# A change to a kernel

A Trainium2 kernel in raw Bass. Each change is traced through the code before it is run; then its result is given, and at the end why.

## The inputs

From the reference program:

~~~python
D_MODEL = 1024
BATCH = 1
SEQ = 128
DEPTH = 2
DEC_BATCH = 1
DEC_SEQ = 512
PAST_LEN = 128
GRID_W = 64
EPS = 1e-6
ROPE_BASE = 10000.0
BLOCK = 128
DN_HEADS = 4
DN_DK = 128
DN_DV = 128
DN_CONV = 3
DN_CHUNK = 64
MLA_HEADS = 4
MLA_Q_LORA = 256
MLA_KV_LORA = 128
MLA_NOPE = 64
MLA_ROPE = 32
MLA_V = 64
SWA_HEADS = 4
SWA_KV_HEADS = 2
SWA_HD = 64
WINDOW = 128
D_FF = 4 * D_MODEL
N_MOD = 6
DN_CONV_CH = 2 * DN_HEADS * DN_DK + DN_HEADS * DN_DV
IN_SPLITS = (DN_CONV_CH, DN_HEADS * DN_DV, DN_HEADS, DN_HEADS, DN_HEADS, DN_HEADS,
             MLA_Q_LORA, MLA_KV_LORA, MLA_ROPE,
             SWA_HEADS * SWA_HD, SWA_KV_HEADS * SWA_HD, SWA_KV_HEADS * SWA_HD)
IN_W = sum(IN_SPLITS)
MIX_W = DN_HEADS * DN_DV + MLA_HEADS * MLA_V + SWA_HEADS * SWA_HD
MLA_SCALE = (MLA_NOPE + MLA_ROPE) ** -0.5
SWA_SCALE = SWA_HD ** -0.5
kernel_name = 'hybrid_flow_prefix_step'
~~~

The reference program's inputs, by name, type and shape:

~~~text
x_prompt: float32 [1, 128, 1024]
x_sample: float32 [1, 512, 1024]
state_dn: float32 [1, 2, 2, 4, 128, 128]
cache_mla_ckv: float32 [1, 2, 128, 128]
cache_mla_krope: float32 [1, 2, 128, 32]
cache_swa_k: float32 [1, 2, 128, 2, 64]
cache_swa_v: float32 [1, 2, 128, 2, 64]
c: float32 [1, 1024]
c_ctx: float32 [1024]
ada_w: float32 [2, 1024, 6144]
ada_b: float32 [2, 6144]
norm1_g: float32 [2, 1024]
norm2_g: float32 [2, 1024]
w_in: float32 [2, 1024, 2992]
dn_conv_w: float32 [2, 3, 1536]
dn_a_log: float32 [2, 2, 4]
dn_dt_bias: float32 [2, 2, 4]
dn_norm_g: float32 [2, 128]
mla_q_norm_g: float32 [2, 256]
mla_w_uq: float32 [2, 256, 384]
mla_kv_norm_g: float32 [2, 128]
mla_w_ukv: float32 [2, 128, 512]
swa_sink: float32 [2, 4]
w_out: float32 [2, 1024, 1024]
w_ff1: float32 [2, 1024, 4096]
w_ff2: float32 [2, 4096, 1024]
final_norm_g: float32 [1024]
~~~

## The kernel

This version passes the check below. Parts that the changes do not touch are left out, as marked.

~~~python
from contextlib import ExitStack
import numpy as np
import concourse.bass as bass
from concourse import mybir
F32 = mybir.dt.float32
F32R = mybir.dt.float32r
ALU = mybir.AluOpType
ACT = mybir.ActivationFunctionType
AX = mybir.AxisListType
P = 128
D = 1024
KT = D // P
DEPTH = 2
LAT, CTX = 512, 128
T = LAT + CTX
NB = T // P
LB = LAT // P
PAST = 128
EPS = 1e-6
GRID_W = 64
H = 4
CH = 256
P2W = 244
TMC = 6 * P2W
DFF = 4096
Z0, G0, CQ0, CKV0, KR0, SQ0, SK0, SV0 = 0, 512, 528, 784, 912, 944, 1200, 1328
CQ, CKV, KR = 256, 128, 32
NOPE, MV = 64, 64
QH = NOPE + KR
HD, KVH = 64, 2
MSCALE = float(QH) ** -0.5
SSCALE = float(HD) ** -0.5
CW = 644
C_LAT, C_CTX = 1, 514
CHUNKS = 6 + 6 + 4 + 32
LEVELS = 7
NEG = -1.0e30
K_ID = 0
K_M = K_ID + P
K_TRI = K_M + 2 * LEVELS * P
K_NEG = K_TRI + 2 * P
K_SWA = K_NEG + 2 * P
K_CM = K_SWA + 4 * P
K_SM = K_CM + LB * 16
K_CS = K_SM + LB * 16
K_SS = K_CS + LB * 32
K_ONE = K_SS + LB * 32
K_EPS = K_ONE + P
K_N = K_EPS + 2
V_ADA, V_N1, V_N2, V_W, V_DN, V_QN = 0, 48, 56, 64, 100, 101
V_N = 103
R_KVG, R_ALOG, R_DT, R_SINK = 0, 128, 136, 144
R_N = 148
# ... lines 54 to 74 left out
def build(nc, t):
    ctx = ExitStack()
    with ctx:
        at = [16512]
        def place(name, shape, dt=F32, where=None):
            size = int(np.prod(shape[1:])) * 4
            if where is None:
                where = at[0]
                at[0] += (size + 31) // 32 * 32
            return nc.alloc_sbuf_tensor_at(name, shape, dt, offset=where)
        def region(size):
            at[0] += size
            return at[0] - size
        def sem(name):
            return ctx.enter_context(nc.semaphore(name))
        K = place("K", [P, K_N])
        X = place("X", [P, KT, T])
        RAW = [place(f"RAW{i}", [P, KT * CH]) for i in range(2)]
        r_split = region(4 * KT * CH * 4)
        HI = [place(f"HI{i}", [P, KT * CH], F32R, r_split + i * 2 * KT * CH * 4) for i in range(2)]
        LO = [place(f"LO{i}", [P, KT * CH], F32R, r_split + (2 * i + 1) * KT * CH * 4) for i in range(2)]
        r_h = region(2 * KT * T * 4)
        HH = place("HH", [P, KT, T], F32R, r_h)
        HL = place("HL", [P, KT, T], F32R, r_h + KT * T * 4)
        r_z = region(12 * CW * 4 + H * T * 4)
        FH = place("FH", [P, KT, T], F32R, r_z)
        FL = place("FL", [P, KT, T], F32R, r_z + KT * T * 4)
        NX = place("NX", [P, KT, T], F32, r_z)
        QKV = place("QKV", [P, 12, CW], F32, r_z)
        OACC = place("OACC", [P, NB, H * P], F32, r_z + 12 * CW * 4)
        r_tm = region(NB * TMC * 4)
        TM = place("TM", [P, NB, TMC], F32, r_tm)
        MODR = place("MODR", [2, 2 * D], F32, r_tm)
        SQA = place("SQA", [P, T], F32, r_tm + 6 * D * 4)
        VEC = place("VEC", [P, V_N])
        ROW = place("ROW", [P, R_N])
        WUQ = place("WUQ", [P, 2, H * QH])
        WUKV = place("WUKV", [P, H * (NOPE + MV)])
        CKC = place("CKC", [P, PAST])
        KRC = place("KRC", [P, KR])
        SKC = place("SKC", [HD, KVH, PAST])
        SVC = place("SVC", [P, KVH * HD])
        SC = place("SC", [P, KT, 2])
        FG = place("FG", [P, KT])
        MOD = place("MOD", [P, 6 * KT, 2])
        GAIN = place("GAIN", [P, 2, KT, 2])
        RT = place("RT", [P, NB])
        TC = [place(f"TC{i}", [P, CW]) for i in range(2)]
        RB = TC[0][:, 0:T]
        SMALL = place("SMALL", [P, 14, 40])
        ADA = [place(f"ADA{i}", [P, KT, 512], F32, w) for i, w in
               enumerate((r_h, r_h + 16384, r_z, r_z + 16384))]
        MODB = [place(f"MODB{i}", [2, 512], F32, r_h + 32768 + i * 2048) for i in range(2)]
        tb = [r_h + i * 4096 for i in range(10)]
        def two(name, k):
            return [place(f"{name}{d}", [P, H, P], F32, tb[k] + d * 2048) for d in range(2)]
        XS = two("XS", 0)
        EG = [place(f"EG{d}", [P, H, P], F32, r_split + 2 * KT * CH * 4 + H * T * 4 + d * 2048) for d in range(2)]
        DT = two("DT", 1)
        DTB, PP = two("DTB", 2), two("PP", 2)
        KE, QE = two("KE", 3), two("QE", 4)
        CM, VS = two("CM", 5), two("VS", 5)
        AT = two("AT", 6)
        UU = two("UU", 7)
        TT, VN = two("TT", 8), two("VN", 8)
        SS = two("SS", 9)
        KTOK = place("KTOK", [P, H, T], F32, r_split + 2 * KT * CH * 4)
        o = r_z
        QT = place("QT", [P, H, T], F32, o); o += H * T * 4
        KTT = place("KTT", [P, H, T + PAST], F32, o); o += H * (T + PAST) * 4
        VM = place("VM", [P, NB + 1, H, MV], F32, o); o += (NB + 1) * H * MV * 4
        QTOK = place("QTOK", [P, NB, H, QH], F32, o)
        o = r_h
        KFULL = place("KFULL", [P, NB + 1, H, QH], F32, o)
        RP = [place(f"RP{i}", [P, LB, H, 32], F32, o + i * 2048) for i in range(4)]
        o += (NB + 1) * H * QH * 4
        CQN = place("CQN", [P, NB, CQ], F32, o)
        o += NB * CQ * 4
        CQT = place("CQT", [P, 2, T], F32, o)
        o += 2 * T * 4
        CKT = place("CKT", [P, T + PAST], F32, o); o += (T + PAST) * 4
        PB = [place(f"PB{i}", [P, T], F32, o + i * T * 4) for i in range(2)]; o += 2 * T * 4
        PT = [place(f"PT{i}", [P, T], F32, o + i * T * 4) for i in range(2)]; o += 2 * T * 4
        RQ = [place(f"RQ{i}", [P, LB, H, 16], F32, r_split + 2 * KT * CH * 4 + i * 1024) for i in range(4)]
        assert o <= tb[9], (o, tb[9])
        DNSQ = place("DNSQ", [P, NB * H * P], F32, r_h)
        STAT = place("STAT", [P, 10, 20])
        assert at[0] <= 229344, at[0]
        PS = ctx.enter_context(nc.psum_tensor("PS", [P, 8, 512], F32))
        def bank(i):
            return PS[:, i, :]
        def pair(i, n=T):
            return PS[:, 2 * i:2 * i + 2, :].rearrange("p a b -> p (a b)")[:, 0:n]
        def even(i):
            return PS[:, 2 * i:2 * i + 2, 0:T // 2]
        def even_at(i, lo, hi):
            a = lo // (T // 2)
            return PS[:, 2 * i + a, lo - a * (T // 2):hi - a * (T // 2)]
        def two_halves(x):
            return x.rearrange("p (a b) -> p a b", a=2)
# ... lines 175 to 177 left out
        def heads(mask, n=H):
            return mask.unsqueeze(1).broadcast_to([P, n, P])
        def toks(b):
            return slice(b * P, (b + 1) * P)
        def cblk(b):
            c = C_CTX if b == LB else C_LAT + b * P
            return slice(c, c + P)
# ... lines 185 to 204 left out
        S = {n: sem(n) for n in names}
        def chain(eng, name):
            n = [0]
            def link(ins):
                n[0] += 1
                ins.then_inc(S[name], 1)
                eng.wait_ge(S[name], n[0])
            return link
        def square_sum(pool, x, base, done):
            n = base
            for k in range(KT):
                t_ = x(k)
# ... lines 217 to 225 left out
        with nc.Block() as block:
            @block.sync
            def _(sp):
                sp.dma_start(X[:, :, :], t["xT"]).then_inc(x_in, 16)
                for n in range(2):
                    sp.dma_start(RAW[n][:, :], t["ws"][n]).then_inc(raw_in[n], 16)
                sp.dma_start(SC[:, :, :], t["cvec"]).then_inc(setup, 16)
                sp.dma_start(FG[:, :], t["fg"]).then_inc(setup, 16)
                sp.dma_start(K[:, :], t["K"]).then_inc(setup, 16)
                sp.wait_ge(lo_ready, 1)
                sp.dma_start(RAW[0][:, :], t["ws"][2]).then_inc(raw_in[0], 16)
                sp.wait_ge(setup, 48)
            @block.scalar
            def _(act):
                act.wait_ge(x_in, 16)
                for k in range(KT):
                    nc.scalar.activation(NX[:, k, :], X[:, k, :], ACT.Square).then_inc(first_sq, 1)
                act.wait_ge(raw_in[0], 16)
                nc.scalar.copy(HI[0][:, :], RAW[0][:, :]).then_inc(hi_ready, 1)
                act.wait_ge(setup, 48)
                nc.scalar.activation(SC[:, :, :], SC[:, :, :], ACT.Silu).then_inc(silu_c, 1)
            @block.vector
            def _(dve):
                for k in range(1, KT):
                    dve.wait_ge(first_sq, k + 1)
                    if k >= 2:
                        dve.wait_ge(first_sum, k - 1)
                    nc.vector.tensor_tensor(SQA[:, :], NX[:, 0, :] if k == 1 else SQA[:, :], NX[:, k, :],
                                            ALU.add).then_inc(first_sum, 1)
                dve.wait_ge(hi_ready, 1)
                nc.vector.tensor_tensor(LO[0][:, :], RAW[0][:, :], HI[0][:, :].bitcast(F32),
                                        ALU.subtract).then_inc(lo_ready, 1)
        def hi_next(act, l, half, s):
            m = 1 - s
            act.wait_ge(raw_in[m], (l * (CHUNKS // 2) + half + 1 + s) * 16)
            nc.scalar.copy(HI[m][:, :], RAW[m][:, :]).then_inc(hi_ready, 1)
        def lo_next(dve, l, half, s):
            m = 1 - s
            dve.wait_ge(hi_ready, l * CHUNKS + half * 2 + s + 2)
            nc.vector.tensor_tensor(LO[m][:, :], RAW[m][:, :], HI[m][:, :].bitcast(F32),
                                    ALU.subtract).then_inc(lo_ready, 1)
        def wstat(pe, out, s, u, mh, ml):
            last = None
            for k in range(KT):
                c = slice(k * CH + u * P, k * CH + (u + 1) * P)
                for w, m in ((HI[s], mh), (HI[s], ml), (LO[s], mh)):
                    for a in range(2):
                        last = pe.matmul(out[:, a, :], w[:, c], m[:, k, a * T // 2:(a + 1) * T // 2],
                                         start=(k == 0 and w is HI[s] and m is mh),
                                         stop=(k == KT - 1 and w is LO[s]))
            return last
        def norm_act(act, q, gained):
            act.wait_ge(S["nssq"], q + 1)
            nc.scalar.activation(RT[:, :], bank(4)[:, 0:NB], ACT.Sqrt, bias=eps,
                                 scale=1.0 / D).then_inc(S["nrt"], 1)
            if gained:
                for k in range(KT):
                    act.wait_ge(S["nfull"], q * KT + k + 1)
                    nc.scalar.copy(HH[:, k, :], NX[:, k, :]).then_inc(S["nhi"], 1)
        def norm_pe(pe, q):
            if q:
                pe.wait_ge(S["nsq"], 2 * KT - 1)
            for b in range(NB):
                last = pe.matmul(bank(4)[:, b:b + 1], SQA[:, toks(b)], one, start=True, stop=True)
            last.then_inc(S["nssq"], 1)
            pe.wait_ge(S["nrt"], 2 * q + 2)
            for b in range(NB):
                last = pe.transpose(pair(3)[:, toks(b)], RT[:, b:b + 1].to_broadcast([P, P]), ident)
            last.then_inc(S["nrb"], 1)
# ... lines 295 to 311 left out
        def norm_pool(pool, q):
            for k in range(KT):
                pool.wait_ge(S["nhi"], q * KT + k + 1)
                nc.gpsimd.tensor_tensor(HL[:, k, :], NX[:, k, :], HH[:, k, :].bitcast(F32),
                                        ALU.subtract).then_inc(S["nlo"], 1)
        with nc.Fori(0, DEPTH) as l:
            with nc.Block() as block:
                @block.sync
                def _(sp):
                    par = [(VEC[:, :], t["vec"][l]), (WUQ[:, :, :], t["wuq"][l]), (WUKV[:, :], t["wukv"][l]),
                           (CKC[:, :], t["ckc"][l]), (KRC[:, :], t["krc"][l]), (SKC[:, :, :], t["skc"][l]),
                           (SVC[:, :], t["svc"][l]), (ROW[:, :], t["row"][l].partition_broadcast(P))]
                    for dst, src in par:
                        sp.dma_start(dst, src).then_inc(S["par_in"], 16)
                    for s in range(4):
                        sp.dma_start(ADA[s][:, :, :], t["ada"][l, s]).then_inc(S[f"ada_in{s}"], 16)
                    def refill(i, s):
                        sp.wait_ge(lo_ready, l * CHUNKS + i * 2 + s + 2)
                        sp.dma_start(RAW[1 - s][:, :], t["ws"][l * CHUNKS + i * 2 + s + 3]
                                     ).then_inc(raw_in[1 - s], 16)
                    with sp.Fori(0, 6) as i:
                        for s in range(2):
                            refill(i, s)
                    sp.wait_ge(S["p2_mm"], 6 * NB)
                    for j in range(8):
                        if j >= 2:
                            sp.wait_ge(S["adb_mm"], j - 1)
                        sp.dma_start(ADA[j % 2][:, :, :], t["ada"][l, 4 + j]).then_inc(S[f"ada_in{j % 2}"], 16)
                    with sp.Fori(0, CHUNKS // 2 - 6) as i:
                        for s in range(2):
                            refill(i + 6, s)
                @block.gpsimd
                def _(pool):
                    norm_pool(pool, 0)
                    pool.wait_ge(S["nlo"], KT)
                    for c in (0, C_LAT + LAT, C_CTX + CTX):
                        nc.gpsimd.memset(QKV[:, :, c:c + 1], 0.0).then_inc(S["pads"], 1)
                    egr = SMALL[:, 6, :].rearrange("p (b d h) -> p b d h", b=NB, d=2)
                    for s in range(NB):
                        for d in range(2):
                            v = 2 * s + d
                            b = s if d == 0 else LB - 1 - s
                            if s == LB:
                                continue
                            pool.wait_ge(S["eg"], v + 1)
                            pool.wait_ge(S["chat"], 16)
                            if s:
                                pool.wait_ge(S["om"], v - 1)
                            nc.gpsimd.tensor_tensor(KE[d][:, :, :], QKV[:, 4:8, cblk(b)], EG[d][:, :, :],
                                                    ALU.mult).then_inc(S["keq"], 1)
                            nc.gpsimd.tensor_tensor(QE[d][:, :, :], QKV[:, 0:4, cblk(b)], EG[d][:, :, :],
                                                    ALU.mult).then_inc(S["keq"], 1)
                        for d in range(2):
                            v = 2 * s + d
                            b = LB if s == LB else (s if d == 0 else LB - 1 - s)
                            if s == LB - 1:
                                continue
                            k = v if s < LB else v - 2
                            pool.wait_ge(S["vn"], v + 1)
                            nc.gpsimd.tensor_tensor(VS[d][:, :, :], VN[d][:, :, :],
                                                    egr[:, b, d, :].unsqueeze(2).broadcast_to([P, H, P]),
                                                    ALU.mult).then_inc(S["vs"], 1)
                    pool.wait_ge(S["xtr"], KT)
                    def updated(done, base):
                        def x(k):
                            pool.wait_ge(S[done], base + k + 3)
                            return X[:, k, :]
                        return x
                    square_sum(pool, updated("out_ev", 0), 0, S["nsq"])
                    norm_pool(pool, 1)
                    with pool.Fori(0, 4) as c:
                        with pool.Fori(0, 4) as i:
                            for u in range(2):
                                pool.wait_ge(S["f1_hi"], (c * 8 + i * 2 + u + 1))
                                nc.gpsimd.tensor_tensor(TC[u][:, 0:T], TC[u][:, 0:T], TC[u][:, 0:T],
                                                        ALU.mult).then_inc(S["pool_seq"], 1)
                                pool.wait_ge(S["pool_seq"], c * 8 + i * 2 + u + 1)
                                nc.gpsimd.tensor_tensor(FL[:, i * 2 + u, :], TC[u][:, 0:T],
                                                        FH[:, i * 2 + u, :].bitcast(F32),
                                                        ALU.subtract).then_inc(S["f1_lo"], 1)
                    square_sum(pool, updated("f2_ev", 24), 2 * KT - 1, S["nsq"])
                    pool.wait_ge(S["st"], 16 * 6)
                @block.scalar
                def _(act):
                    norm_act(act, 0, True)
                    act.wait_ge(S["pads"], 3)
                    with act.Fori(0, 3) as i:
                        for s in range(2):
                            for u in range(2):
                                j = i * 4 + s * 2 + u
                                act.wait_ge(S["p1_mm"], j + 1)
                                for lo, hi, g in thirds:
                                    last = nc.scalar.copy(QKV[:, j, lo + 1 + g:hi + 1 + g], even_at(u, lo, hi))
# ... lines 405 to 424 left out
                    act.wait_ge(S["p2_ev"], 6 * NB + 2)
                    act.dma_start(t["new_kr"][l], TM[:, LB, KR0:KR0 + KR]).then_inc(S["st"], 16)
                    act.dma_start(t["new_k"][l], TM[:, LB, SK0:SK0 + KVH * HD]).then_inc(S["st"], 16)
                    act.dma_start(t["new_v"][l], TM[:, LB, SV0:SV0 + KVH * HD]).then_inc(S["st"], 16)
                    act.wait_ge(S["p2_ev"], 6 * NB)
                    nc.scalar.activation(TM[:, :, Z0:Z0 + 512], TM[:, :, Z0:Z0 + 512], ACT.Silu).then_inc(S["zsilu"], 1)
                    act.wait_ge(S["silu"], 12 + 2)
                    for k in range(8):
# ... lines 433 to 443 left out
                    nc.scalar.activation(SMALL[:, 1, :].rearrange("p (b g) -> p b g", b=NB),
                                         TM[:, :, G0 + 8:G0 + 16], ACT.Exp, scale=-1.0).then_inc(S["gate_x"], 1)
                    act.wait_ge(S["gate_e"], 2)
                    nc.scalar.activation(SMALL[:, 10, :], SMALL[:, 11, :], ACT.Ln).then_inc(S["gate_x"], 1)
# ... lines 448 to 450 left out
                    for h in range(H):
                        act.wait_ge(S["vtr"], h + 1)
                        nc.scalar.copy(QKV[:, 8 + h, 0:T], pair(2 + h % 2)).then_inc(S["vte"], 1)
                    for h in range(H):
                        act.wait_ge(S["ktr"], h + 1)
                        nc.scalar.copy(KTOK[:, h, :], pair(2 + h % 2)).then_inc(S["kte"], 1)
                    act.wait_ge(S["p2_mm"], 6 * NB)
                    def gate_exp(s, d):
                        v = 2 * s + d
                        act.wait_ge(S["dtm"], v + 1)
                        if s:
                            act.wait_ge(S["keq"], 2 * v - 2)
                        nc.scalar.activation(EG[d][:, :, :], bank(4 * d + 2).rearrange("p (h c) -> p h c", h=H),
                                             ACT.Exp).then_inc(S["eg"], 1)
                    def decay_exp(s, d):
                        act.wait_ge(S["dta"], 2 * s + d + 1)
                        nc.scalar.activation(DT[d][:, :, :], DT[d][:, :, :], ACT.Exp).then_inc(S["de"], 1)
# ... lines 468 to 497 left out
                    act.wait_ge(S["mcq"], 2 * NB)
                    act.dma_start(t["new_ckv"][l], TM[:, LB, CKV0:CKV0 + CKV]).then_inc(S["st"], 16)
                    for k in range(3):
                        act.wait_ge(S["mtr"], k + 1)
                        if k < 2:
                            nc.scalar.activation(CQT[:, k, :], pair(k), ACT.Identity,
                                                 scale=VEC[:, V_QN + k:V_QN + k + 1]).then_inc(S["mte"], 1)
                        else:
                            nc.scalar.copy(CKT[:, 0:T], pair(k)).then_inc(S["mte"], 1)
                    nc.scalar.copy(CKT[:, T:T + PAST], CKC[:, :]).then_inc(S["mte"], 1)
                    for b in range(NB):
                        act.wait_ge(S["qm_"], b + 1)
                        nc.scalar.copy(QTOK[:, b, :, :],
                                       bank(b % 2)[:, 0:H * QH].rearrange("p (h c) -> p h c", h=H)).then_inc(S["qev"], 1)
                    for h in range(H):
                        act.wait_ge(S["qtr"], h + 1)
                        nc.scalar.copy(QT[0:QH, h, :], pair(h % 2)[0:QH, :]).then_inc(S["qte"], 1)
                        act.wait_ge(S["ktr2"], h + 1)
                        nc.scalar.copy(KTT[0:QH, h, :], pair(2 + h % 2, T + PAST)[0:QH, :]).then_inc(S["kte2"], 1)
                    def attend_act(pre, n, scale, sink):
                        def exps(a):
# ... lines 519 to 536 left out
                        def copies(a):
                            w = key_width(a, n, sink)
                            act.wait_ge(S[pre + "pt"], a + 1)
                            if a >= 2:
                                act.wait_ge(S[pre + "pv"], a - 1)
                            nc.scalar.copy(PT[a % 2][:, 0:w], pair(2)[:, 0:w]).then_inc(S[pre + "pc"], 1)
                        for a in range(NB * H + 1):
                            if a < NB * H:
# ... lines 545 to 547 left out
                    attend_act("a", T, MSCALE, False)
                    for h in range(H):
                        act.wait_ge(S["qtr"], H + h + 1)
                        nc.scalar.copy(QT[0:HD, h, :], pair(h % 2)[0:HD, :]).then_inc(S["qte"], 1)
                    for h in range(KVH):
                        act.wait_ge(S["ktr2"], H + h + 1)
                        nc.scalar.copy(KTT[0:HD, h, 0:T], pair(2 + h % 2)[0:HD, :]).then_inc(S["kte2"], 1)
                        nc.scalar.copy(KTT[0:HD, h, T:T + PAST], SKC[:, h, :]).then_inc(S["kcp"], 1)
                    attend_act("b", 4 * P, SSCALE, True)
                    for k in range(KT):
                        act.wait_ge(S["xtr"], k + 1)
                        if k < H:
                            nc.scalar.activation(HH[:, k, :], pair(k % 2), ACT.Identity,
                                                 scale=VEC[:, V_DN:V_DN + 1]).then_inc(S["xhi"], 1)
                        else:
                            nc.scalar.copy(HH[:, k, :], pair(k % 2)).then_inc(S["xhi"], 1)
                    with act.Fori(0, 2) as i:
                        for s in range(2):
                            act.wait_ge(S["out_mm"], i * 4 + s * 2 + 1)
                            hi_next(act, l, i + 6, s)
                    act.wait_ge(S["out_ev"], KT + 2)
                    norm_act(act, 1, True)
                    with act.Fori(0, 4) as c:
                        with act.Fori(0, 2) as i:
                            for s in range(2):
                                for u in range(2):
                                    j = c * 8 + i * 4 + s * 2 + u
                                    act.wait_ge(S["f1_mm"], j + 1)
                                    act.wait_ge(S["f1_lo"], j + 1)
                                    nc.scalar.activation(two_halves(TC[u][:, 0:T]), even(u),
                                                         ACT.Relu).then_inc(S["f1_ev"], 1)
                                    act.wait_ge(S["f1_ev"], j + 3)
                                    nc.scalar.activation(FH[:, i * 4 + s * 2 + u, :], TC[u][:, 0:T],
                                                         ACT.Square).then_inc(S["f1_hi"], 1)
                                    if u == 0:
                                        hi_next(act, l, c * 4 + i + 8, s)
                        with act.Fori(0, 2) as i:
                            for s in range(2):
                                act.wait_ge(S["f2_mm"], c * 8 + i * 4 + s * 2 + 1)
                                hi_next(act, l, c * 4 + i + 10, s)
                @block.vector
                def _(dve):
# ... lines 590 to 596 left out
                    def bias(n, lo, hi):
                        link(nc.vector.tensor_tensor(MOD[:, lo:hi, :],
                                                     bank(n)[:, 0:2 * (hi - lo)].rearrange("p (j g) -> p j g", g=2),
                                                     VEC[:, lo:hi].unsqueeze(2).broadcast_to([P, hi - lo, 2]), ALU.add))
                    def gain(q, sc, gv):
                        link(nc.vector.scalar_tensor_tensor(out=GAIN[:, q, :, :], in0=MOD[:, sc:sc + KT, :], scalar=1.0,
                                                            in1=VEC[:, gv:gv + KT].unsqueeze(2).broadcast_to([P, KT, 2]),
                                                            op0=ALU.add, op1=ALU.mult))
                    bias(5, 0, 2 * KT)
                    gain(0, KT, V_N1)
                    def adb_row(j):
                        dve.wait_ge(S["adb_mm"], j + 1)
                        nc.vector.tensor_copy(MODB[j % 2][:, :], bank(2)[0:2, :]).then_inc(S["adb_ev"], 1)
# ... lines 610 to 630 left out
                    R = [SMALL[:, k, :] for k in range(14)]
# ... lines 632 to 680 left out
                    def hb(i):
                        return bank(i).rearrange("p (h c) -> p h c", h=H)
                    def bc(x, b, d):
                        return x[:, b, d, :].unsqueeze(2).broadcast_to([P, H, P])
                    nbeta = SMALL[:, 2, :].rearrange("p (b d h) -> p b d h", b=NB, d=2)
                    blocks = [[LB if s == LB else (s if d == 0 else LB - 1 - s) for d in range(2)] for s in range(NB)]
                    def exponents(s):
                        for d in range(2):
                            v = 2 * s + d
                            dve.wait_ge(S["gb"], v + 1)
                            nc.vector.tensor_tensor(DT[d][:, :, :], hb(4 * d + 2), bc(gc, blocks[s][d], d),
                                                    ALU.subtract).then_inc(S["dtm"], 1)
                            dve.wait_ge(S["dtm"], v + 1)
                            nc.vector.tensor_tensor(DT[d][:, :, :], DT[d][:, :, :],
                                                    heads(K[:, K_NEG + d * P:K_NEG + (d + 1) * P]),
                                                    ALU.add).then_inc(S["dta"], 1)
                    def scaled_decays(s):
                        for d in range(2):
                            dve.wait_ge(S["de"], 2 * s + d + 1)
                            nc.vector.tensor_tensor(DTB[d][:, :, :], DT[d][:, :, :], bc(nbeta, blocks[s][d], d),
                                                    ALU.mult).then_inc(S["dtn"], 1)
# ... lines 702 to 797 left out
                    def rotate(x1, x2, cos, sin, tmp):
                        t0, t1, t2, t3 = tmp
                        nc.vector.tensor_tensor(t0, x1, cos, ALU.mult)
                        nc.vector.tensor_tensor(t1, x2, sin, ALU.mult)
                        nc.vector.tensor_tensor(t2, x1, sin, ALU.mult)
                        link(nc.vector.tensor_tensor(t3, x2, cos, ALU.mult))
                        nc.vector.tensor_tensor(x1, t0, t1, ALU.subtract)
                        link(nc.vector.tensor_tensor(x2, t2, t3, ALU.add))
# ... lines 806 to 809 left out
                    for b in range(NB + 1):
                        dve.wait_ge(S["kvm"], b + 1)
                        src = bank(2 + b % 2).rearrange("p (h c) -> p h c", h=H)
                        nc.vector.tensor_copy(KFULL[:, b, :, 0:NOPE], src[:, :, 0:NOPE])
                        rope = TM[:, b, KR0:KR0 + KR] if b < NB else KRC[:, :]
                        nc.vector.tensor_copy(KFULL[:, b, :, NOPE:QH], rope.unsqueeze(1).broadcast_to([P, H, KR]))
                        nc.vector.tensor_copy(VM[:, b, :, :], src[:, :, NOPE:NOPE + MV]).then_inc(S["kve"], 1)
# ... lines 817 to 822 left out
                    def attend_dve(pre, n, scale, sink, col0):
# ... lines 824 to 847 left out
                        def outs(a):
                            b, h = divmod(a, H)
                            half = lambda h: 64 * (h // 2 if sink else h % 2)
                            dve.wait_ge(S[pre + "ex"], a + 1)
                            if sink:
                                link(nc.vector.tensor_tensor(STAT[:, 4, a:a + 1], STAT[:, 4, a:a + 1],
                                                             STAT[:, 5, a:a + 1], ALU.add))
                            link(nc.vector.reciprocal(STAT[:, 6, a:a + 1], STAT[:, 4, a:a + 1]))
                            dve.wait_ge(S[pre + "pv"], a + 1)
                            nc.vector.tensor_scalar(TM[:, b, col0 + h * 64:col0 + (h + 1) * 64], bank(6 + a % 2)[:, half(h):half(h) + 64],
                                                    STAT[:, 6, a:a + 1], None, ALU.mult).then_inc(S[pre + "out"], 1)
                        for a in range(NB * H + 2):
# ... lines 860 to 863 left out
                    attend_dve("a", T, MSCALE, False, CQ0)
                    coss = K[:, K_CS:K_CS + LB * 32].rearrange("p (b c) -> p b c", b=LB)
                    sins = K[:, K_SS:K_SS + LB * 32].rearrange("p (b c) -> p b c", b=LB)
                    for c0, nh in ((SQ0, H), (SK0, KVH)):
                        x = TM[:, 0:LB, c0:c0 + nh * HD].rearrange("p b (h c) -> p b h c", h=nh)
                        rotate(x[:, :, :, 0:32], x[:, :, :, 32:64], coss.unsqueeze(2).broadcast_to([P, LB, nh, 32]),
                               sins.unsqueeze(2).broadcast_to([P, LB, nh, 32]), [RP[i][:, :, 0:nh, :] for i in range(4)])
                    nc.vector.tensor_copy(RP[0][:, 0, 0, 0:1], RP[0][:, 0, 0, 0:1]).then_inc(S["mrt"], 1)
                    attend_dve("b", 4 * P, SSCALE, True, SQ0)
                    dve.wait_ge(S["st"], 16 * 6)
                    for k in range(KT):
                        dve.wait_ge(S["xhi"], k + 1)
                        nc.vector.scalar_tensor_tensor(out=HL[:, k, :], in0=pair(k % 2),
                                                       scalar=VEC[:, V_DN:V_DN + 1] if k < H else 1.0,
                                                       in1=HH[:, k, :].bitcast(F32), op0=ALU.mult,
                                                       op1=ALU.subtract).then_inc(S["xlo"], 1)
                    def residual(j, u, tile, gate, done):
                        for lo, hi, g in thirds:
                            last = nc.vector.scalar_tensor_tensor(out=X[:, tile, lo:hi], in0=even_at(u, lo, hi),
                                                                  scalar=MOD[:, gate + tile, g:g + 1],
                                                                  in1=X[:, tile, lo:hi], op0=ALU.mult, op1=ALU.add)
                        last.then_inc(S[done], 1)
                    with dve.Fori(0, 2) as i:
                        for s in range(2):
                            for u in range(2):
                                dve.wait_ge(S["out_mm"], i * 4 + s * 2 + u + 1)
                                if u == 0:
                                    lo_next(dve, l, i + 6, s)
                                residual(0, u, i * 4 + s * 2 + u, 2 * KT, "out_ev")
                    norm_dve(dve, 1, GAIN[:, 1, :, :], MOD[:, 3 * KT:4 * KT, :])
                    with dve.Fori(0, 4) as c:
# ... lines 895 to 897 left out
                        with dve.Fori(0, 2) as i:
                            for s in range(2):
                                for u in range(2):
                                    dve.wait_ge(S["f2_mm"], c * 8 + i * 4 + s * 2 + u + 1)
                                    if u == 0:
                                        lo_next(dve, l, c * 4 + i + 10, s)
                                    dve.wait_ge(S["f2_ev"], c * 8 + i * 4 + s * 2 + u + 2)
                                    residual(0, u, i * 4 + s * 2 + u, 5 * KT, "f2_ev")
                @block.tensor
                def _(pe):
# ... lines 908 to 910 left out
                            pe.wait_ge(S["ada_ev"], s - 1)
                        for k in range(KT):
                            last = pe.matmul(bank(6 + s % 2)[0:2, :], SC[:, k, :], ADA[s][:, k, :],
                                             start=(k == 0), stop=(k == KT - 1))
                        last.then_inc(S["ada_mm"], 1)
                    pe.wait_ge(S["ada_ev"], 4)
                    for j in range(2 * KT):
                        last = pe.transpose(bank(5)[:, 2 * j:2 * j + 2], MODR[:, toks(j)], ident[0:2, 0:2])
                    last.then_inc(S["mod_t"], 1)
                    for n in ("silu", "p1_ev", "p2_ev", "out_ev", "f1_ev", "f2_ev", "f1_lo"):
                        pe.sem_inc(S[n], 2)
                    norm_pe(pe, 0)
                    pe.wait_ge(S["nlo"], KT)
                    with pe.Fori(0, 3) as i:
                        for s in range(2):
                            pe.wait_ge(lo_ready, l * CHUNKS + i * 2 + s + 1)
                            for u in range(2):
                                pe.wait_ge(S["p1_ev"], i * 4 + s * 2 + u + 1)
                                wstat(pe, even(u), s, u, HH, HL).then_inc(S["p1_mm"], 1)
                    with pe.Fori(0, 3) as i:
                        for s in range(2):
                            pe.wait_ge(lo_ready, l * CHUNKS + i * 2 + s + 7)
                            for b in range(NB):
                                pe.wait_ge(S["p2_ev"], i * 10 + s * NB + b + 1)
                                out = bank(4 + (s * NB + b) % 2)[:, 0:P2W]
                                for k in range(KT):
                                    c = slice(k * P2W, (k + 1) * P2W)
                                    for m, w in ((HH, HI[s]), (HH, LO[s]), (HL, HI[s])):
                                        last = pe.matmul(out, m[:, k, toks(b)], w[:, c],
                                                         start=(k == 0 and m is HH and w is HI[s]),
                                                         stop=(k == KT - 1 and m is HL))
                                last.then_inc(S["p2_mm"], 1)
                    def adb(j):
# ... lines 944 to 1006 left out
                    def gate_sums(s):
                        for d in range(2):
                            for h in range(H):
                                last = pe.matmul(bank(4 * d + 2)[:, toks(h)],
                                                 g[:, blocks[s][d], d, h:h + 1].to_broadcast([P, P]),
                                                 K[:, K_TRI + d * P:K_TRI + (d + 1) * P], start=True, stop=True)
                            last.then_inc(S["gb"], 1)
# ... lines 1014 to 1111 left out
                    pe.wait_ge(S["kve"], NB + 1)
                    def turn(dst, src, blocks, done):
                        for b in range(blocks):
                            x = src(b)
                            last = pe.transpose(dst[0:x.shape[1], toks(b)], x, ident)
                        last.then_inc(S[done], 1)
# ... lines 1118 to 1126 left out
                    def attend_pe(pre, n, sink, w, vals):
# ... lines 1128 to 1146 left out
                        def weighed(a):
                            b, h = divmod(a, H)
                            pe.wait_ge(S[pre + "ex"], a + 1)
                            if a >= 1:
                                pe.wait_ge(S[pre + "pc"], a)
                            vs = key_blocks(b, sink)
                            for i, (slot, _) in enumerate(vs):
                                last = pe.transpose(pair(2)[:, toks(i)], PB[a % 2][:, toks(slot)], ident)
                            last.then_inc(S[pre + "pt"], 1)
                        def values(a):
                            b, h = divmod(a, H)
                            pe.wait_ge(S[pre + "pc"], a + 1)
                            if a >= 2:
                                pe.wait_ge(S[pre + "out"], a - 1)
                            vs = key_blocks(b, sink)
                            for i, (_, key) in enumerate(vs):
                                last = pe.matmul(bank(6 + a % 2)[:, 0:P], PT[a % 2][:, toks(i)], vals(key, h),
                                                 start=(i == 0), stop=(i == len(vs) - 1))
                            last.then_inc(S[pre + "pv"], 1)
                        for a in range(NB * H + 2):
# ... lines 1167 to 1170 left out
                            if a >= 2:
                                values(a - 2)
                    attend_pe("a", T, False, QH, lambda key, h: VM[:, key, h // 2 * 2:h // 2 * 2 + 2, :])
                    pe.wait_ge(S["mrt"], 4)
                    pe.wait_ge(S["aout"], NB * H)
                    for h in range(H):
                        if h >= 2:
                            pe.wait_ge(S["qte"], H + h - 1)
                        turn(pair(h % 2), lambda b: TM[:, b, SQ0 + h * HD:SQ0 + (h + 1) * HD], NB, "qtr")
                    for h in range(KVH):
                        turn(pair(2 + h % 2), lambda b: TM[:, b, SK0 + h * HD:SK0 + (h + 1) * HD], NB, "ktr2")
                    pe.wait_ge(S["qte"], 2 * H)
                    pe.wait_ge(S["kte2"], H + KVH)
                    pe.wait_ge(S["kcp"], KVH)
                    def window_values(key, h):
                        return SVC[:, :] if key == NB else TM[:, key, SV0:SV0 + KVH * HD]
                    attend_pe("b", 4 * P, True, HD, window_values)
                    pe.wait_ge(S["o_dn"], 1)
                    pe.wait_ge(S["bout"], NB * H)
                    cols = [Z0 + k * P for k in range(4)] + [CQ0, CQ0 + P, SQ0, SQ0 + P]
                    for k in range(KT):
                        if k >= 2:
                            pe.wait_ge(S["xlo"], k - 1)
                        turn(pair(k % 2), lambda b: TM[:, b, cols[k]:cols[k] + P], NB, "xtr")
                    pe.wait_ge(S["xlo"], KT)
                    with pe.Fori(0, 2) as i:
                        for s in range(2):
                            pe.wait_ge(lo_ready, l * CHUNKS + i * 2 + s + 13)
                            for u in range(2):
                                pe.wait_ge(S["out_ev"], i * 4 + s * 2 + u + 1)
                                wstat(pe, even(u), s, u, HH, HL).then_inc(S["out_mm"], 1)
                    norm_pe(pe, 1)
                    pe.wait_ge(S["nlo"], 2 * KT)
                    with pe.Fori(0, 4) as c:
                        with pe.Fori(0, 2) as i:
                            for s in range(2):
                                pe.wait_ge(lo_ready, l * CHUNKS + c * 8 + i * 2 + s + 17)
                                pe.wait_ge(S["f2_ev"], c * 8 + 2)
                                for u in range(2):
                                    pe.wait_ge(S["f1_ev"], c * 8 + i * 4 + s * 2 + u + 1)
                                    wstat(pe, even(u), s, u, HH, HL).then_inc(S["f1_mm"], 1)
                        with pe.Fori(0, 2) as i:
                            for s in range(2):
                                pe.wait_ge(lo_ready, l * CHUNKS + c * 8 + i * 2 + s + 21)
                                pe.wait_ge(S["f1_lo"], c * 8 + 8 + 2)
                                for u in range(2):
                                    pe.wait_ge(S["f2_ev"], c * 8 + i * 4 + s * 2 + u + 1)
                                    wstat(pe, even(u), s, u, FH, FL).then_inc(S["f2_mm"], 1)
            with nc.Block() as block:
                @block.sync
                def _(sp):
                    for n in names:
                        sp.sem_clear(S[n])
        with nc.Block() as block:
            @block.scalar
            def _(act):
                norm_act(act, 0, False)
            @block.tensor
            def _(pe):
                norm_pe(pe, 0)
            @block.vector
            def _(dve):
                norm_dve(dve, 0, None, None)
            @block.sync
            def _(sp):
                for k in range(KT):
                    sp.wait_ge(S["nfull"], k + 1)
                    sp.dma_start(t["yT"][:, k, :], NX[:, k, :]).then_inc(S["st"], 16)
                sp.wait_ge(S["st"], 16 * KT)
                for s in range(2):
                    sp.wait_ge(raw_in[s], 16 * (DEPTH * CHUNKS // 2 + 2 - s))
def key_blocks(b, sink):
    if b == LB:
        return [(0, LB)]
    if not sink:
        return [(i, i) for i in range(LB)] + [(LB, NB)]
    left = [(0, b - 1)] if b > 0 else []
    right = [(3, b + 1)] if b < LB - 1 else []
    return left + [(1, NB), (2, b)] + right
def key_width(a, n, sink):
    return len(key_blocks(a // H, sink)) * P
def lay_out(i):
    a = {k: np.asarray(v) for k, v in i.items()}
    L = DEPTH
    c = np.ascontiguousarray
    def tiles(w, cols):
        l, k, n = w.shape
        w = w.reshape(l, k // P, P, n // cols, cols).transpose(0, 3, 2, 1, 4).reshape(l, n // cols, P, -1)
        return w
    w_in = a["w_in"]
# ... lines 1261 to 1272 left out
    def fm(v):
        return v.reshape(L, -1, P).transpose(0, 2, 1)
# ... lines 1275 to 1296 left out
OUTS = {"yT": (P, KT, T), "new_dn": (DEPTH, 2, P, H, P), "new_ckv": (DEPTH, CTX, CKV),
        "new_kr": (DEPTH, CTX, KR), "new_k": (DEPTH, CTX, KVH * HD), "new_v": (DEPTH, CTX, KVH * HD)}
def program(nc, arrays):
    t = {}
    for name, x in arrays.items():
        t[name] = nc.dram_tensor(name, x.shape, F32, kind="ExternalInput").ap()
    for name, shape in OUTS.items():
        t[name] = nc.dram_tensor(name, shape, F32, kind="ExternalOutput").ap()
    build(nc, t)
def kernel(**inputs):
    import concourse.bacc as bacc
    from concourse.bass_utils import run_bass_kernel_spmd
    nc = bacc.Bacc("TRN2", target_bir_lowering=False, num_devices=1)
    arrays = lay_out(inputs)
    program(nc, arrays)
    r = run_bass_kernel_spmd(nc, [arrays], core_ids=[0]).results[0]
    y = np.ascontiguousarray(r["yT"].transpose(2, 1, 0)).reshape(T, D)
    return (y[None, LAT:], y[None, :LAT],
            np.ascontiguousarray(r["new_dn"].transpose(0, 1, 3, 2, 4))[None],
            r["new_ckv"][None], r["new_kr"][None],
            r["new_k"].reshape(1, DEPTH, CTX, KVH, HD), r["new_v"].reshape(1, DEPTH, CTX, KVH, HD))
~~~

## The check

Each version is built for the chip and then run in the instruction-level simulator with its race detector on. The run must end, and the outputs must be finite and agree with the reference within bounds. A version can fail by a data race, a semaphore race, a deadlock, NaN or inf, wrong values, a read of memory that it has not written, or a refusal by the build. The simulator fills memory that was never written with NaN and refuses most reads of bytes that still belong to an earlier tile.

## Change 1, to the kernel above

~~~diff
--- before.py
+++ after.py
@@ -264,9 +264,10 @@
             dve.wait_ge(hi_ready, l * CHUNKS + half * 2 + s + 2)
             nc.vector.tensor_tensor(LO[m][:, :], RAW[m][:, :], HI[m][:, :].bitcast(F32),
                                     ALU.subtract).then_inc(lo_ready, 1)
-        def wstat(pe, out, s, u, mh, ml):
+        def wstat(pe, out, s, u, mh, ml, tile_done, base):
             last = None
             for k in range(KT):
+                pe.wait_ge(S[tile_done], base + k + 1)
                 c = slice(k * CH + u * P, k * CH + (u + 1) * P)
                 for w, m in ((HI[s], mh), (HI[s], ml), (LO[s], mh)):
                     for a in range(2):
@@ -557,10 +558,10 @@
                     for k in range(KT):
                         act.wait_ge(S["xtr"], k + 1)
                         if k < H:
-                            nc.scalar.activation(HH[:, k, :], pair(k % 2), ACT.Identity,
+                            nc.scalar.activation(HH[:, k, :], pair(2 + k % 2), ACT.Identity,
                                                  scale=VEC[:, V_DN:V_DN + 1]).then_inc(S["xhi"], 1)
                         else:
-                            nc.scalar.copy(HH[:, k, :], pair(k % 2)).then_inc(S["xhi"], 1)
+                            nc.scalar.copy(HH[:, k, :], pair(2 + k % 2)).then_inc(S["xhi"], 1)
                     with act.Fori(0, 2) as i:
                         for s in range(2):
                             act.wait_ge(S["out_mm"], i * 4 + s * 2 + 1)
@@ -873,7 +874,7 @@
                     dve.wait_ge(S["st"], 16 * 6)
                     for k in range(KT):
                         dve.wait_ge(S["xhi"], k + 1)
-                        nc.vector.scalar_tensor_tensor(out=HL[:, k, :], in0=pair(k % 2),
+                        nc.vector.scalar_tensor_tensor(out=HL[:, k, :], in0=pair(2 + k % 2),
                                                        scalar=VEC[:, V_DN:V_DN + 1] if k < H else 1.0,
                                                        in1=HH[:, k, :].bitcast(F32), op0=ALU.mult,
                                                        op1=ALU.subtract).then_inc(S["xlo"], 1)
@@ -920,13 +921,12 @@
                     for n in ("silu", "p1_ev", "p2_ev", "out_ev", "f1_ev", "f2_ev", "f1_lo"):
                         pe.sem_inc(S[n], 2)
                     norm_pe(pe, 0)
-                    pe.wait_ge(S["nlo"], KT)
                     with pe.Fori(0, 3) as i:
                         for s in range(2):
                             pe.wait_ge(lo_ready, l * CHUNKS + i * 2 + s + 1)
                             for u in range(2):
                                 pe.wait_ge(S["p1_ev"], i * 4 + s * 2 + u + 1)
-                                wstat(pe, even(u), s, u, HH, HL).then_inc(S["p1_mm"], 1)
+                                wstat(pe, even(u), s, u, HH, HL, "nlo", 0).then_inc(S["p1_mm"], 1)
                     with pe.Fori(0, 3) as i:
                         for s in range(2):
                             pe.wait_ge(lo_ready, l * CHUNKS + i * 2 + s + 7)
@@ -1191,31 +1191,29 @@
                     for k in range(KT):
                         if k >= 2:
                             pe.wait_ge(S["xlo"], k - 1)
-                        turn(pair(k % 2), lambda b: TM[:, b, cols[k]:cols[k] + P], NB, "xtr")
-                    pe.wait_ge(S["xlo"], KT)
+                        turn(pair(2 + k % 2), lambda b: TM[:, b, cols[k]:cols[k] + P], NB, "xtr")
                     with pe.Fori(0, 2) as i:
                         for s in range(2):
                             pe.wait_ge(lo_ready, l * CHUNKS + i * 2 + s + 13)
                             for u in range(2):
                                 pe.wait_ge(S["out_ev"], i * 4 + s * 2 + u + 1)
-                                wstat(pe, even(u), s, u, HH, HL).then_inc(S["out_mm"], 1)
+                                wstat(pe, even(u), s, u, HH, HL, "xlo", 0).then_inc(S["out_mm"], 1)
                     norm_pe(pe, 1)
-                    pe.wait_ge(S["nlo"], 2 * KT)
                     with pe.Fori(0, 4) as c:
                         with pe.Fori(0, 2) as i:
                             for s in range(2):
                                 pe.wait_ge(lo_ready, l * CHUNKS + c * 8 + i * 2 + s + 17)
-                                pe.wait_ge(S["f2_ev"], c * 8 + 2)
                                 for u in range(2):
+                                    pe.wait_ge(S["f2_ev"], c * 8 + u + 1)
                                     pe.wait_ge(S["f1_ev"], c * 8 + i * 4 + s * 2 + u + 1)
-                                    wstat(pe, even(u), s, u, HH, HL).then_inc(S["f1_mm"], 1)
+                                    wstat(pe, even(u), s, u, HH, HL, "nlo", KT).then_inc(S["f1_mm"], 1)
                         with pe.Fori(0, 2) as i:
                             for s in range(2):
                                 pe.wait_ge(lo_ready, l * CHUNKS + c * 8 + i * 2 + s + 21)
-                                pe.wait_ge(S["f1_lo"], c * 8 + 8 + 2)
                                 for u in range(2):
+                                    pe.wait_ge(S["f1_ev"], c * 8 + 9 + u)
                                     pe.wait_ge(S["f2_ev"], c * 8 + i * 4 + s * 2 + u + 1)
-                                    wstat(pe, even(u), s, u, FH, FL).then_inc(S["f2_mm"], 1)
+                                    wstat(pe, even(u), s, u, FH, FL, "f1_lo", c * 8 + 2).then_inc(S["f2_mm"], 1)
             with nc.Block() as block:
                 @block.sync
                 def _(sp):
~~~

### Trace

1. The diff, hunk by hunk.
 - `wstat` gains `tile_done, base` and, per `k`, `pe.wait_ge(S[tile_done], base + k + 1)`.
 - ACT `xhi` loop: source moves from `pair(k % 2)` (banks 0-3) to `pair(2 + k % 2)` (banks 4-7).
 - DVE `xlo` loop: the same move of `in0`.
 - First projection: `nlo >= KT` before the loop goes; `wstat` gets `"nlo", 0`.
 - PE `xtr` transposes move to banks 4-7, `xlo >= KT` goes, and the output projection gets `"xlo", 0`.
 - f1: `nlo >= 2*KT` goes and `"nlo", KT` comes; `f2_ev >= c*8+2` becomes `c*8+u+1`, per `u`.
 - f2: `f1_lo >= c*8+10` goes; `f1_ev >= c*8+9+u` and `"f1_lo", c*8+2` come.

2. Callers of `wstat`. The printed calls are p1, out, f1 and f2, and all four pass six or more values matching the new signature. p2 writes its matmuls inline. The bases `0`, `KT` and `c*8+2` are integers or loop expressions of the form already given to `wait_ge`. The operands of matmul, activation and `scalar_tensor_tensor` keep their shape: `pair(3)` is banks 6-7, columns 0:640, and each transpose of 128 columns stays within one bank (4 x 128 = 512, then 128). The DVE instruction still has one tensor input from PSUM. No bytes are added to SBUF.

3. p1: is each tile written before its read? The pool writes `HL[:, k, :]` and increments `nlo` after `nhi >= k+1`, which follows ACT's `HH[:, k, :]`. So `nlo >= k+1` covers both halves of tile `k`. Trip `k=0` needs 1, `k=4` needs 5, `k=7` needs 8; later trips pass at once. Only the pool increments `nlo`, and its completion needs all eight cores, as the Trainium skill's GPSIMD page states; each core takes its instructions in order, so counts stand for tiles 0 to k.

4. p1: what else did `nlo >= KT` guard? `QKV` and `NX` share `r_z`. ACT copies into `QKV` only after `pads` 3 (after the pool's own `nlo >= KT`) and `p1_mm >= j+1`. The first `p1_mm` comes from a matmul after the `k=7` wait, so all of `NX` has been consumed. PSUM: `norm_pe` uses bank 4 and `pair(3)`, banks 6-7; `even(0)` and `even(1)` are banks 0-3. `norm_dve` is partly left out, but whatever reads `pair(3)` is in banks 6-7. p2 then takes banks 4 and 5. Bank 4's reader raises `nrt`, on which PE waits. Bank 5's reader, `bias`, stands behind `link` on DVE; it and `gain` come before the normalisation whose results p1 awaited to `nlo` 8. That part is closed.

5. `xtr`: are banks 4-7 free? During attention `copies` reads `pair(2)` and `outs` reads `bank(6 + a % 2)`. PE waits `S["bout"] >= NB*H` = 20 before the first `turn`, so banks 6 and 7 have been read. `values(19)` waited for `bpc >= 20`, so banks 4 and 5 have been read too. The alternation holds: `k=2` waits `xlo >= 1`, the reader of `pair(2)` at `k=0`; `k=7` waits `xlo >= 6`, the reader of `pair(3)` at `k=5`. ACT's read precedes DVE's by `xhi`. All three sides use `2 + k % 2`.

6. Output projection: does it collide with the last transposes' readers? While DVE reads banks 4-7, PE writes banks 0-3. Were scores in banks 0-3 still being read? Scores and maxes are partly left out, but `bout` 20 follows `bex` 20, and the old `turn(pair(0))` needed those banks at the same point with that same wait. More directly, `weighed` and `outs` both wait for `ex`, and the exponentials consume the scores and the maxima. `wstat` at `k` needs `xlo >= k+1`, after `HH[k]` and `HL[k]`; the last demand is 8 = KT.

7. SQA lies in `TM`'s bytes at `r_tm + 6*D*4`. Can the pool's `square_sum` overwrite `TM` while a transpose reads it? The pool first waits `xtr >= KT`, so all transposes are complete. Its body is partly left out; each `x(k)` waits `out_ev >= k+3`. The starting 2 plus one residual gives 3, and that residual needed `out_mm` 1, thus `xlo` 8.

8. `norm_pe(1)`: bank 4 and banks 6-7 were last read for `xlo` 7 and 8, and PE passed `xlo >= 8` inside `wstat`. It also waits `nsq >= 15`, and the pool's last step needs `out_ev >= 10`, so all eight residuals have finished reading banks 0-3 before f1 starts.

9. f1, first chunk: `KT + k + 1` runs 9 to 16 while the pool's second `norm_pool` counts 9 to 16. `FH` has `NX`'s bytes. ACT writes `FH[0]` only after `f1_mm >= 1`, whose matmuls waited `nlo` 16, when ACT and pool have read every `NX` tile. `TC[0]` also holds `RB`; its uses in making `NX` are complete by then, since `nlo` 16 implies `nfull` 16.

10. f1, `f2_ev`: PE puts 2 in and each residual adds one. For `c=1`, `u=0` needs 9, which is 2+7: the residual of j=6, last reader of `even(0)`. `u=1` needs 10: j=7, last reader of `even(1)`. For `c=3` the demands are 25 and 26, against 2+23 and 2+24. For `c=0` they are 1 and 2, met by the increments PE made itself.

11. Does the weaker `u=0` wait let ACT overwrite `FH[0]` while f2's last `wstat` reads it? ACT's write needs `f1_mm >= c*8+1`, raised by a matmul queued behind that `wstat`. The Trainium skill's TensorE page says matmuls start and end in program order; LDWEIGHTS may only be pulled ahead, and the earlier matmuls are complete. `FL` follows through `f1_hi`.

12. f2: `even(0)` was last read by the Relu of j=8c+6, which brings `f1_ev` to 2+8c+7 = 8c+9; `even(1)` by j=8c+7, giving 8c+10. The waits `c*8+9+u` match. Tile `k` needs `f1_lo >= 8c+3+k`; the pool reaches exactly that after `FL[k]`, following `f1_hi` for `FH[k]`. For `c=3, k=7` that is 34 = 2+32, the final count.

13. Can the waits close a cycle? During f2's partial start, the pool needs only `f1_hi`, ACT needs only `f1_mm` already raised and `raw_in`. For the output projection, DVE's `xlo` needs ACT's `xhi`, and that needs `xtr`, whose transposes are all issued earlier on PE. DVE's lines in f1 are left out; the printed weight chain waits on nothing new. The clears stay in a later Block.

14. Finding: the riskiest access is the next chunk's f1 write to `even(0)` while DVE still reads `even(1)`; `pe.wait_ge(S["f2_ev"], c * 8 + u + 1)` separates them by bank. Every removed wait is replaced by one that covers the same tile or bank. The forecast is a pass, with a small remainder for omitted lines and detector strictness.

Verdict before the run: it passes the check (chance of passing: 92 in 100).

### Result

The version passed the check.

## Why change 1 passed

A near version failed with a data race:

~~~text
PsumBankConflict: PSUM bank conflict (core 0): PE WRITE(PS) and the earlier Activation READ(PS) both use PSUM bank 0, partitions 0-31, and nothing orders them: the earlier instruction is Activation instruction #367 and engine PE is only synchronized with Activation instructions through #366.
Prior Instruction I-1515 : ACT TensorCopy wait:S[xtr]>=7 out=[dt.float32r@HH_57_set+3840:[[5120, 128], [1, 640]]] in=[dt.float32@PS_set:[[4096, 128], [1, 640]]]  update:S[xhi]++1
[cut]
~~~

From that version to this one:

~~~diff
--- before.py
+++ after.py
@@ -559,8 +559,8 @@
                         act.wait_ge(S["xtr"], k + 1)
                         if k < H:
-                            nc.scalar.activation(HH[:, k, :], pair(k % 2), ACT.Identity,
+                            nc.scalar.activation(HH[:, k, :], pair(2 + k % 2), ACT.Identity,
                                                  scale=VEC[:, V_DN:V_DN + 1]).then_inc(S["xhi"], 1)
                         else:
-                            nc.scalar.copy(HH[:, k, :], pair(k % 2)).then_inc(S["xhi"], 1)
+                            nc.scalar.copy(HH[:, k, :], pair(2 + k % 2)).then_inc(S["xhi"], 1)
                     with act.Fori(0, 2) as i:
                         for s in range(2):
@@ -875,5 +875,5 @@
                     for k in range(KT):
                         dve.wait_ge(S["xhi"], k + 1)
-                        nc.vector.scalar_tensor_tensor(out=HL[:, k, :], in0=pair(k % 2),
+                        nc.vector.scalar_tensor_tensor(out=HL[:, k, :], in0=pair(2 + k % 2),
                                                        scalar=VEC[:, V_DN:V_DN + 1] if k < H else 1.0,
                                                        in1=HH[:, k, :].bitcast(F32), op0=ALU.mult,
@@ -1192,5 +1192,5 @@
                         if k >= 2:
                             pe.wait_ge(S["xlo"], k - 1)
-                        turn(pair(k % 2), lambda b: TM[:, b, cols[k]:cols[k] + P], NB, "xtr")
+                        turn(pair(2 + k % 2), lambda b: TM[:, b, cols[k]:cols[k] + P], NB, "xtr")
                     with pe.Fori(0, 2) as i:
                         for s in range(2):
~~~

The place most likely to break was the start of the output projection. Change 1 removes `pe.wait_ge(S["xlo"], KT)` and lets `wstat(pe, even(u), s, u, HH, HL, "xlo", 0)` begin once `xlo` is 6 (PE's wait before the transpose at `k=7`; its own first wait is only `xlo >= 1`), while ACT and DVE may still read the last two transposes out of PSUM. `even(0)` and `even(1)` are banks 0-3. The transposes now go to `pair(2 + k % 2)`, banks 4-7, in all three places: PE's `turn`, ACT's `xhi` source and DVE's `in0`. So the early matmuls and the late readers never share a bank.

The near version kept `pair(k % 2)`, banks 0-3. Its message names a PE write to bank 0 against an ACT copy waiting on `S[xtr]>=7` and updating `xhi`. That is the copy at `k=6`, which reads `pair(0)`. The lines shown do not print the PE instruction; by the code, PE's next write to bank 0 after the `k=6` transpose is the first output-projection matmul into `even(0)`, whose own wait is only `xlo >= 1`. PE's last wait among the transposes, at `k=7`, is `xlo >= 6`, which covers readers up to `k=5`, matching "only synchronized with Activation instructions through #366".

The rule, from the message and the Trainium skill's PSUM page: two engines on one bank and quadrant must be ordered. In the kernel before the change, `xlo >= KT` ordered them.

The trace in hindsight. The forecast was right. Step 6 decided it: "While DVE reads banks 4-7, PE writes banks 0-3", with step 5 showing those banks free through `bout` 20. Recounted: `xlo >= 6` at `k=7`, `f2_ev` 9 and 10 for `c=1`, 25 and 26 for `c=3`, `f1_lo` 34 at the end; all agree.

One step says too much: step 13's "ACT needs only `f1_mm` already raised and `raw_in`" leaves out `act.wait_ge(S["f1_lo"], j + 1)` and ACT's wait on its own `f1_ev`. Its conclusion stands, since the pool raises `f1_lo` after `f1_hi` and its own `pool_seq`, and waits there on nothing from PE. Steps 4, 6, 7 and 13 rest partly on left-out lines of `norm_dve`, scores, `square_sum` and DVE's f1 part; the pass settles those doubts for the checker, not for a chip (not run). Step 14 ranks the f1 write to `even(0)` as riskiest; the near version's run shows the output projection's banks failing when left in place.

To carry over. When one wait for all tiles becomes a wait per tile before a matmul group, check, besides the operands, whether the group's PSUM banks are still read by the engines that produce the later tiles; the old wait may have guarded both.
